# A change to a kernel

A Trainium2 kernel in raw Bass. Each change is traced through the code before it is run; then its result is given, and at the end why.

## The inputs

From the reference program:

~~~python
D_MODEL = 1024
BATCH = 1
SEQ = 512
DEPTH = 2
DEC_BATCH = 8
DEC_SEQ = 8
PAST_LEN = 4096
PAGE_SIZE = 128
POOL_WIDTH = D_MODEL // 2
POOL_WINDOWS = (2, 4, 8, 16)
POOL_GROUPS = len(POOL_WINDOWS)
POOL_GROUP_DIM = POOL_WIDTH // POOL_GROUPS
POOL_BUF = max(POOL_WINDOWS) - 1
RET_WIDTH = D_MODEL - POOL_WIDTH
RET_HEADS = 4
RET_HEAD_DIM = RET_WIDTH // RET_HEADS
RET_CHUNK = 128
ROPE_BASE = 10000.0
IN_WIDTH = POOL_WIDTH + 4 * RET_WIDTH
N_EXPERT_GROUPS = 4
EXPERTS_PER_GROUP = 4
N_EXPERTS = N_EXPERT_GROUPS * EXPERTS_PER_GROUP
EXPERT_TOP_K = 2
D_EXPERT = D_MODEL // 4
RMS_EPS = 1e-6
GN_EPS = 1e-5
kernel_name = "hybrid_pool_retention_hmoe_step"
_drawn_inputs = setup_inputs
def setup_inputs(seed: int = 0) -> dict:
    key = jax.random.key(seed)
    ks = jax.random.split(key, 20)
    f32 = jnp.float32
    nrm = lambda k, s, sc: jax.random.normal(k, s, f32) * sc
    return {
        "x_prompt": nrm(ks[0], (BATCH, SEQ, D_MODEL), 1.0),
        "x_sample": nrm(ks[1], (DEC_BATCH, DEC_SEQ, D_MODEL), 1.0),
        "cache_pool": nrm(ks[2], (DEPTH, DEC_BATCH, POOL_BUF, POOL_WIDTH), 1.0),
        "state_ret": nrm(ks[3], (DEPTH, DEC_BATCH, RET_HEADS, RET_HEAD_DIM, RET_HEAD_DIM), 0.5),
        "norm_mix": 1.0 + nrm(ks[4], (DEPTH, D_MODEL), 0.02),
        "w_in": nrm(ks[5], (DEPTH, D_MODEL, IN_WIDTH), D_MODEL ** -0.5),
        "w_pool": nrm(ks[6], (DEPTH, POOL_GROUPS, POOL_GROUP_DIM, POOL_GROUP_DIM), POOL_GROUP_DIM ** -0.5),
        "pool_scale": 1.0 + nrm(ks[7], (DEPTH, POOL_WIDTH), 0.1),
        "ret_gn": 1.0 + nrm(ks[8], (DEPTH, RET_WIDTH), 0.02),
        "w_out": nrm(ks[9], (DEPTH, D_MODEL, D_MODEL), D_MODEL ** -0.5),
        "norm_ffn": 1.0 + nrm(ks[10], (DEPTH, D_MODEL), 0.02),
        "w_router_group": nrm(ks[11], (DEPTH, D_MODEL, N_EXPERT_GROUPS), D_MODEL ** -0.5),
        "b_router_group": nrm(ks[12], (DEPTH, N_EXPERT_GROUPS), 0.01),
        "w_router_expert": nrm(ks[13], (DEPTH, D_MODEL, N_EXPERTS), D_MODEL ** -0.5),
        "b_router_expert": nrm(ks[14], (DEPTH, N_EXPERTS), 0.01),
        "w_gate": nrm(ks[15], (DEPTH, N_EXPERTS, D_MODEL, D_EXPERT), D_MODEL ** -0.5),
        "w_up": nrm(ks[16], (DEPTH, N_EXPERTS, D_MODEL, D_EXPERT), D_MODEL ** -0.5),
        "w_down": nrm(ks[17], (DEPTH, N_EXPERTS, D_EXPERT, D_MODEL), D_EXPERT ** -0.5),
        "norm_final": 1.0 + nrm(ks[18], (D_MODEL,), 0.02),
    }
def setup_inputs(seed=0):
    import zlib
    import numpy as np
    out = dict(_drawn_inputs(seed))
    spreads = {}
    factors = {'ret_gn': 3.214, 'b_router_group': 2.782, 'b_router_expert': 11.819, 'norm_final': 8.385}
    for name, (base, spread) in spreads.items():
        noise = np.random.default_rng([zlib.crc32(name.encode()), seed]).standard_normal(out[name].shape)
        drawn = base * np.exp(spread * noise) if base else spread * noise
        out[name] = __import__('jax').numpy.asarray(drawn.astype(out[name].dtype))
    for name, factor in factors.items():
        out[name] = (out[name] * factor).astype(out[name].dtype)
    return out
~~~

## The kernel

This version passes the check below. Parts that the changes do not touch are left out, as marked.

~~~python
from contextlib import ExitStack
import numpy as np
import concourse.bass as bass
from concourse import mybir
ALU = mybir.AluOpType
ACT = mybir.ActivationFunctionType
AX = mybir.AxisListType
F32 = mybir.dt.float32
F32R = mybir.dt.float32r
BF16 = mybir.dt.bfloat16
I32 = mybir.dt.int32
U32 = mybir.dt.uint32
P = 128
D = 1024
SEQ, DECB, DECS, PAST = 512, 8, 8, 4096
NL = 2
KC = D // P
NT = 5
LAST = NT - 1
NSAMP = DECB * DECS
# ... lines 21 to 24 left out
BUF = 15
# ... lines 26 to 49 left out
def constant_tables():
# ... lines 51 to 55 left out
    pos[:, LAST] = PAST + p % DECS
# ... lines 57 to 71 left out
    def kdecay_sample(first):
        late = np.where(np.arange(NH) >= first, f(DECS), f(0))[None]
        return np.exp(((DECS - 1.0 - (p % DECS)).astype(f)[:, None] - late) * log_g[None]) * scale
# ... lines 75 to 77 left out
    seq_mask = (p[:, None] // DECS == np.arange(DECB)[None]) & (p[:, None] < NSAMP)
    valid = np.ones((P, NT), f)
    valid[NSAMP:, LAST] = 0
    parts = {
        "ident": np.eye(P), "inv": np.broadcast_to(invc[None], (P, NH, 16)),
        "cos": np.cos(ang), "sin": np.sin(ang), "nsin": -np.sin(ang),
        "decay": np.stack([decay(P), decay(DECS)], 1),
        "cosT": np.concatenate([np.cos(ang)[:, :LAST]] * 2, 2).transpose(2, 1, 0),
        "sinT": np.concatenate([np.sin(ang)[:, :LAST], -np.sin(ang)[:, :LAST]], 2).transpose(2, 1, 0),
        "gneps": np.stack([row_eps(P), by_half(row_eps(DECS))], 1),
# ... lines 88 to 92 left out
        "quarters": p[:, None] % 32 == np.arange(20)[None],
# ... lines 94 to 106 left out
    chunk = np.exp(f(P) * log_g), np.exp(f(DECS) * log_g)
    return at, np.concatenate(cols, 1).astype(f), tri.astype(f), chunk
def build(nc, a, o):
# ... lines 110 to 114 left out
    with ctx:
# ... lines 116 to 121 left out
        def tile(name, shape, dt=F32, off=None):
            size = int(np.prod(shape[1:])) * (2 if dt == BF16 else 4)
            return nc.alloc_sbuf_tensor_at(name, shape, dt, offset=place(size) if off is None else off)
# ... lines 125 to 133 left out
        cpT = tile("cpT", [P, NH, DECB * BUF], off=gn_at + 2048)
        wr_padded = tile("wr", [P, KC * 20 + 12])
        wr = wr_padded[:, 0:KC * 20].rearrange("p (k n) -> p k n", k=KC)
# ... lines 137 to 144 left out
        wgu = [tile(f"wgu{s}", [P, KC, 2 * F], off=slot_at[s]) for s in range(3)]
        wdn = [tile(f"wdn{s}", [P, 2, D], off=slot_at[s] + 16 * 1024) for s in range(3)]
        gul = [tile(f"gul{s}", [P, KC, 2 * F], F32R, off=slot_at[s]) for s in range(3)]
        dnl = [tile(f"dnl{s}", [P, 2, D], F32R, off=slot_at[s] + 16 * 1024) for s in range(3)]
        z = tile("z", [P, NT, 4, PW], off=shared)
        x_in = tile("x_in", [P, KC, SEQ + NSAMP], off=shared)
        raw = [tile(f"raw{i}", [P, PW], off=shared + 40 * 1024 + 2048 * i) for i in range(RAW)]
        region = place(40 * 1024)
# ... lines 153 to 159 stand in the diff
        hgTh = tile("hgTh", [P, KC, P], F32R, off=region + 4096 * 6)
        hgTl = tile("hgTl", [P, KC, P], F32R, off=region + 4096 * 7)
        act = tile("act", [P, F], off=region + 4096 * 9)
        actTh = tile("actTh", [P, 2, P], F32R, off=region + 4096 * 9 + 1024)
        actTl = tile("actTl", [P, 2, P], F32R, off=region + 4096 * 9 + 2048)
        endTh = tile("endTh", [P, 2, P], F32R, off=region + 4096)
        endTl = tile("endTl", [P, 2, P], F32R, off=region + 4096 + 1024)
        pidx = tile("pidx", [P, NT * NE], U32, off=region + 4096 * 9 + 3072)
        tidx = tile("tidx", [P, NT * NE], U32, off=region + 4096 * 9 + 3072 + 320)
        tmpf = tile("tmpf", [P, NT * NE], off=region + 4096 * 9 + 3072 + 640)
        rowidx = tile("rowidx", [P, 2, NE], U32)
        tab = region + 4096 * 3
# ... lines 172 to 182 left out
        hgT = tile("hgT", [P, KC, P], off=region + 4096 * 6)
        actT = tile("actT", [P, 2, P], off=region + 4096 * 9 + 1024)
# ... lines 185 to 201 left out
        lg = route("lg", [P, NT, 20])
        gd = route("gd", [P, NT, 4])
        gds = route("gds", [P, NT, 4])
        brms = route("brms", [P, NT, 20])
# ... lines 206 to 210 left out
        both = route("both", [P, 2, NT, NE], BF16)
# ... lines 212 to 237 left out
        still = tile("still", [P, P], BF16)
        s0_at = [place(4096) for i in range(2)]
        s0 = [tile(f"s0{h}", [P, DECB, P], off=(s0_at + [region + 20 * 1024, region + 24 * 1024])[h]) for h in range(NH)]
        s0_end = [tile(f"s0_end{h}", [P, DECB, P], off=s0_at[h]) for h in range(LATE)]
        kv_end = tile("kv_end", [P, 2 * LATE, P], off=region + 32 * 1024)
        s_out = [s0[2], tile("s_out3", [P, DECB, P], off=region + 32 * 1024)]
# ... lines 244 to 263 left out
        gu3_at, dn3_at = (s0_at[0], d_at), (gn_at, region + 4096 * 8)
# ... lines 265 to 269 left out
        ps = [twin[i // 2][:, i % 2, :] for i in range(8)]
        xn_d = nc.dram_tensor("xn_d", (SEQ + NSAMP, D), F32).ap()
        y_d = nc.dram_tensor("y_d", (2 * TOK, D), F32).ap()
        kv_d = nc.dram_tensor("kv_d", (NSAMP, 2 * LATE, P), F32).ap()
        def sem(name):
            return ctx.enter_context(nc.semaphore(name))
        cst_ld = sem("cst_ld"); row_ld = [sem(f"row_ld{t}") for t in range(NT)]; gain_ld = sem("gain_ld"); gcol_ld = sem("gcol_ld")
        small_ld = sem("small_ld"); raw_ld = [sem(f"raw_ld{i}") for i in range(RAW)]
        s0_ld = [sem(f"s0_ld{h}") for h in range(NH)]; gu_ld = [[sem(f"gu_ld{s}_{h}") for h in range(2)] for s in range(3)]
        dn_ld = [[sem(f"dn_ld{s}_{k}") for k in range(2)] for s in range(3)]
        gu3_ld = [sem(f"gu3_ld{h}") for h in range(2)]; dn3_ld = [sem(f"dn3_ld{k}") for k in range(2)]
        gat = [sem(f"gat{i}") for i in range(3)]
# ... lines 282 to 289 stand in the diff
        xmm = sem("xmm"); xw = sem("xw"); xw_part = sem("xw_part"); z_part = sem("z_part"); z_sum = sem("z_sum"); sg_done = sem("sg_done")
        ut_done = sem("ut_done"); uT_done = sem("uT_done"); win_done = sem("win_done"); d_done = sem("d_done")
        yp_done = sem("yp_done"); phi = sem("phi"); plo = sem("plo")
        rope = sem("rope"); kd_done = sem("kd_done"); qk_tr = sem("qk_tr"); qk_ev = sem("qk_ev")
        sc_mm = sem("sc_mm"); sc_ev = sem("sc_ev"); o_mm = sem("o_mm"); kv_mm = sem("kv_mm");         st_ready = sem("st_ready"); gn_st = sem("gn_st"); gn_rt = sem("gn_rt")
        gn_free = sem("gn_free"); on_done = sem("on_done"); on_tr = sem("on_tr"); ohi = sem("ohi"); olo = sem("olo")
        vb_done = sem("vb_done"); skv_mm = sem("skv_mm"); s_new = sem("s_new"); s_late = sem("s_late"); qm_done = sem("qm_done"); lgq_mm = sem("lgq_mm"); lgq_out = sem("lgq_out")
        names_p = sem("names_p"); names_b = sem("names_b"); rstd_done = sem("rstd_done"); lg_mm = sem("lg_mm"); exp_out = sem("exp_out")
        xg_done = sem("xg_done")
        taken_done = sem("taken_done"); pos_mm = sem("pos_mm")
        tab_ready = sem("tab_ready"); tab_mm = sem("tab_mm"); tidx_done = sem("tidx_done"); most_done = sem("most_done")
        ghi = sem("ghi"); glo = sem("glo"); gpe = sem("gpe")
        dhi = sem("dhi"); dlo = sem("dlo"); dpe = sem("dpe")
        t_mm = sem("t_mm"); hg_hi = sem("hg_hi"); hg_lo = sem("hg_lo"); silu_done = sem("silu_done")
        act_done = sem("act_done"); at_mm = sem("at_mm"); at_hi = sem("at_hi"); at_lo = sem("at_lo")
        yA = sem("yA"); yV = sem("yV")
        comb = sem("comb"); gdiag_done = sem("gdiag_done"); sum_mm = sem("sum_mm")
        ov = [{k: sem(f"ov{L}_{k}") for k in ("ld", "g", "t", "h", "gu", "s", "a", "at", "aT", "d", "y", "sc")}
              for L in range(NL)]
        dve_chain = sem("dve_chain"); pool_chain = sem("pool_chain")
        def c(name, *shape):
            v = cst[:, at[name][0]:at[name][1]]
            if len(shape) == 1:
                return v.rearrange("p (a b) -> p a b", a=shape[0])
            if len(shape) == 2:
                return v.rearrange("p (a b c) -> p a b c", a=shape[0], b=shape[1])
            return v
# ... lines 317 to 326 left out
        def own_queries(h, half):
            return qm[:, h // 2, 2 * (h % 2) + half, :].rearrange("p (b s) -> p b s", s=40)[:, :, 0:DECS]
# ... lines 329 to 344 left out
        def tokens(t):
            return NSAMP if t == LAST else P
# ... lines 347 to 358 left out
        def ffn_hi_done(L):
            return 15 * L + KC
        def ffn_lo_done(L):
            return 15 * L + KC + 1
        def squares(i):
            return 16 * NL + i + 1
        def summed(t):
            return twin[BY_PE[t][0] // 2][0:tokens(t), :, :].rearrange("p a b -> p (a b)")
# ... lines 367 to 375 left out
        def x_there(eng, L, t):
            if L:
                eng.wait_ge(comb, COMBS * (L - 1) + (6, 7, 8, 10, 11)[t])
            else:
                eng.wait_ge(row_ld[t], 16)
                eng.wait_ge(ready0, 4)
# ... lines 382 to 462 left out
        def _(sp):
# ... lines 464 to 468 left out
            def load_gain(n):
                if n:
                    sp.wait_ge(xn_done, 5 * n)
# ... lines 472 to 497 left out
            def overflow(L):
# ... lines 499 to 501 left out
                with sp.If(n > P):
# ... lines 503 to 511 left out
                    for t in range(NT):
                        sp.dma_start(back[t][0:tokens(t), :], y_d[t * P:t * P + tokens(t), :]).then_inc(v["ld"], 16)
                with sp.Else():
                    sp.wait_ge(most_done, L + 1)
            def pool_tables(L):
                if L:
                    sp.wait_ge(comb, COMBS * L)
                sp.dma_start(cpT[:, :, :], a["pool_cols"][L]).then_inc(small_ld, 16)
                sp.dma_start(wpool[:, :, :], a["w_pool"][L]).then_inc(small_ld, 16)
                sp.dma_start(pscale[:, :], a["pool_scale"][L]).then_inc(small_ld, 16)
            def late_tables(L):
                there = small_ld if L else cst_ld
# ... lines 524 to 530 stand in the diff
                sp.wait_ge(dpe, 2 * (NE * L + NE - 2))
                for t in range(NT):
                    sp.dma_start(back[t][0:tokens(t), :], y_d[t * P:t * P + tokens(t), :]).then_inc(gu3_ld[0] if t == 1 else early_ld[min(t, 1)], 16)
            def late_rows(L, t):
                dst = back[LAST][NSAMP:P, :] if t == LAST and L + 1 == NL else term(t, 1)[0:tokens(t), :]
                sp.dma_start(dst, y_d[TOK + t * P:TOK + t * P + tokens(t), :]).then_inc(row_ld[t], 16)
            def store_states(L):
                for h in range(LATE):
                    sp.wait_ge(s_new, LATE * L + h + 1)
# ... lines 540 to 567 left out
            for L in range(NL):
                for s in range(RAW, WIN_STEPS):
# ... lines 570 to 579 left out
                    if s == 20:
                        for t in (3, LAST):
                            z_there(sp, L, 0, t)
                        sp.dma_start(o["new_pool_prompt"][L, 0], unat[P - BUF:P, 3, :]).then_inc(upool_st, 16)
                        sp.dma_start(o["new_pool_sample"][L, :, BUF - DECS:BUF, :], unat[0:NSAMP, LAST, :]).then_inc(upool_st, 16)
# ... lines 585 to 606 left out
                sp.wait_ge(lg_mm, 3 * (L + 1))
# ... lines 608 to 641 left out
                        load_raw(L + 1, s)
                overflow(L)
                for s in range(3):
                    sp.wait_ge(y_sc[s], 16 * EUSES[s] * (L + 1))
                for i, t in enumerate(FINAL if L + 1 == NL else range(NT)):
                    late_rows(L, t)
                    if i == 1 and L + 1 < NL:
                        for s in range(RAW, EARLY[L + 1]):
# ... lines 650 to 657 stand in the diff
        @block.gpsimd
        def _(pool):
            chain = [0]
            def link(ins):
                chain[0] += 1
                ins.then_inc(pool_chain, 1)
                pool.wait_ge(pool_chain, chain[0])
            pool.memset(eps[:, 0:1], EPS_RMS).then_inc(ready0, 1)
            pool.memset(eps[:, 1:2], EPS_GN).then_inc(ready0, 1)
            pool.memset(uT[:, :], 0.0).then_inc(ready0, 1)
            def rotate(L, t, qk):
# ... lines 669 to 675 left out
                last = pool.tensor_tensor(v, ropA[:, :, :, :], ropB[:, :, :, :], ALU.add)
# ... lines 677 to 681 left out
            def rotate_turned(L, h):
# ... lines 683 to 688 left out
                link(pool.tensor_tensor(v, turnA[:, :], turnB[:, :], ALU.add))
            def window(L, g):
# ... lines 691 to 694 left out
                for r in range(g + 1):
# ... lines 696 to 698 left out
                    pool.tensor_tensor(dst[:, lo:UW], src[:, lo:UW], src[:, lo - n:UW - n], ALU.add).then_inc(win_done, 1)
# ... lines 700 to 720 left out
            for L in range(NL):
# ... lines 722 to 748 left out
                for h in range(NH):
                    for half in range(2):
                        last = pool.tensor_copy(own_queries(h, half), qT[:, h, 32 * half:32 * half + 32].rearrange("p (b s) -> p b s", s=DECS))
# ... lines 752 to 763 left out
                for half in range(2):
                    cols = slice(512 * half, 512 * half + 512)
                    pool.wait_ge(xw, 15 * L + NT * (1 + half) + NT)
                    if half == 0:
                        pool.wait_ge(sq_done, 16 * L + 2 * NT)
                    else:
                        pool.wait_ge(sq_done, 16 * L + 3 * NT + 1)
                    pool.tensor_tensor(xn[1][LAST][0:NSAMP, cols], x[0:NSAMP, LAST, cols], gain[0:NSAMP, cols], ALU.mult).then_inc(xg_done, 1)
                pool.wait_ge(lg_mm, 3 * (L + 1))
# ... lines 773 to 816 left out
        def o_hi(eng, L, t):
            eng.wait_ge(on_tr, NT * L + t + 1)
            eng.activation(hT[:, NH:KC, hi_cols(t)], heads(ps[B_ON[t % 2]][:, :])[:, :, 0:tokens(t)], ACT.Copy).then_inc(ohi, 1)
        @block.scalar
        def _(sc):
# ... lines 822 to 824 left out
            def mix_square(L, t):
                x_there(sc, L, t)
                sc.activation(xn[0][t][:, :], x[:, t, :], ACT.Square, accum_out=ss[:, t:t + 1]).then_inc(sq_done, 1)
            def mix_root(L):
                sc.wait_ge(sq_done, 16 * L + NT)
                sc.activation(rms[:, :], ss[:, :], ACT.Sqrt, bias=eps[:, 0:1], scale=1.0 / D).then_inc(rms_done, 1)
            def mix_hi(L, t, halves=range(2)):
                for half in halves:
                    i = 2 * t + half
                    sc.wait_ge(tr_done, 20 * L - 10 + i + 1)
                    sc.activation(hT[:, 4 * half:4 * half + 4, hi_cols(t)],
                                  tr_bank(0, i).rearrange("p (k c) -> p k c", k=4)[:, :, 0:tokens(t)], ACT.Copy).then_inc(hi_done, 1)
            def ffn_square(L, t, half):
# ... lines 838 to 840 left out
                cols = slice(512 * half, 512 * half + 512)
                sc.activation(xn[1][t][:, cols], x[:, t, cols], ACT.Square, accum_out=(ss, ss2)[half][:, t:t + 1]).then_inc(sq_done, 1)
            def ffn_first_half(L):
                sc.wait_ge(sq_done, 16 * L + 2 * NT)
                sc.activation(ssb[:, :], ss[:, :], ACT.Identity, bias=eps[:, 0:1], scale=1.0 / D).then_inc(sq_done, 1)
            def ffn_root(L, t):
                sc.wait_ge(sq_done, 16 * L + 2 * NT + t + 2)
                sc.activation(rms[:, t:t + 1], ss2[:, t:t + 1], ACT.Sqrt, bias=ssb[:, t:t + 1], scale=1.0 / D).then_inc(rms_done, 1)
            def ffn_rows(L, t):
# ... lines 850 to 856 stand in the diff
                n = tokens(t)
                sc.dma_start(xn_d[t * P:t * P + n, :], xn[1][t][0:n, :]).then_inc(xn_st, 16)
            def scaled_rows(L):
                sc.wait_ge(xg_done, 2 * (L + 1))
                sc.wait_ge(rstd_done, 2 * L + 2)
                sc.activation(xn[1][LAST][0:NSAMP, :], xn[1][LAST][0:NSAMP, :], ACT.Copy, scale=rstd[0:NSAMP, LAST:NT]).then_inc(xn_done, 1)
            def late_state(L, h, n):
                sc.wait_ge(skv_mm, 6 * L + LATE_STEPS.index((h, n)) + 1)
# ... lines 865 to 875 left out
            def last_root(i):
                t = FINAL[i]
                n = tokens(t)
                if t in BY_PE:
                    sc.wait_ge(sum_mm, list(BY_PE).index(t) + 1)
                    sc.activation(xn[0][t][0:n, :], summed(t), ACT.Square, accum_out=ss[0:n, t:t + 1]).then_inc(sq_done, 1)
                else:
                    sc.wait_ge(comb, comb_at(t))
                    sc.activation(xn[0][t][:, :], x[:, t, :], ACT.Square, accum_out=ss[:, t:t + 1]).then_inc(sq_done, 1)
                sc.wait_ge(sq_done, squares(i))
                sc.activation(rms[0:n, t:t + 1], ss[0:n, t:t + 1], ACT.Sqrt, bias=eps[0:n, 0:1], scale=1.0 / D).then_inc(rms_done, 1)
# ... lines 887 to 925 left out
            def dn_hi(L, e, s, n, ks=range(2)):
                X = NE * L + e
                for k in ks:
# ... lines 929 to 936 left out
            def rows_hi(L, e, halves=range(2)):
                for half in halves:
                    ks = slice(4 * half, 4 * half + 4)
                    if first(e) and half == 0:
                        sc.wait_ge(t_mm, rows_turned(L, e, 0) - 1)
                        sc.activation(hgTh[:, 0:2, :], ps[3][:, 0:2 * P].rearrange("p (k c) -> p k c", k=2), ACT.Copy).then_inc(hg_hi, 1)
                        ks = slice(2, 4)
                    sc.wait_ge(t_mm, rows_turned(L, e, half))
                    sc.activation(hgTh[:, ks, :], ps[1 + half][:, :].rearrange("p (k c) -> p k c", k=4)[:, ks.start - 4 * half:, :],
# ... lines 946 to 986 left out
                sc.activation(samp[:, :, 1:16], cpT[:, g, :].rearrange("p (b s) -> p b s", b=DECB), ACT.Copy).then_inc(uT_done, 1)
                sc.wait_ge(ut_done, NH * L + g + 1)
                sc.activation(uT[:, 16:16 + SEQ], ps[6][:, :], ACT.Copy).then_inc(uT_done, 1)
                sc.activation(samp[:, :, 16:24], ps[7][:, 0:NSAMP].rearrange("p (b s) -> p b s", b=DECB), ACT.Copy).then_inc(uT_done, 1)
            def pool_hi(L, g):
                sc.wait_ge(small_ld, 96 * L + 64)
                sc.wait_ge(yp_done, NH * L + g + 1)
                sc.activation(hP[:, g, 0:SEQ], ps[6][:, :], ACT.Copy, scale=pscale[:, g:g + 1]).then_inc(phi, 1)
# ... lines 995 to 1001 stand in the diff
                if t == LAST:
                    sc.activation(qT[:, :, :], heads(ps[B_Q][:, :]), ACT.Copy).then_inc(qk_ev, 1)
                sc.activation(kT[:, :, :], heads(ps[B_K][:, :]), ACT.Copy).then_inc(qk_ev, 1)
            def key_decay(L, t):
                sc.wait_ge(rope, NT * L + t + 1)
                if t >= 2:
                    sc.wait_ge(kv_mm, LAST * L + t - 1)
                for h in range(NH):
# ... lines 1010 to 1016 left out
            def first_hi(k):
                raw_there(sc, 0, k)
                sc.activation(hT[:, k, 0:SEQ + NSAMP], x_in[:, k, :], ACT.Copy).then_inc(hi_done, 1)
            sc.dma_start(raw[0][:, :], a["w_in"][0, 0:P, 0:PW]).then_inc(raw_ld[0], 16)
            sc.wait_ge(ready0, 4)
            for L in range(NL):
                if L == 0:
# ... lines 1024 to 1026 left out
                    sc.wait_ge(hi_done, 1)
# ... lines 1028 to 1088 left out
                for t in range(LAST):
                    if t >= 2:
                        logits_out(L, t - 2)
                    ffn_square(L, t, 1)
                    ffn_root(L, t)
                    if t:
                        xn_out(L, t - 1)
                    ffn_rows(L, t)
                xn_out(L, 3)
# ... lines 1098 to 1103 stand in the diff
                table(ACT.Exp)
                sc.wait_ge(taken_done, 2 * L + 2)
                sc.activation(name_p[:, :, :], both[:, :, :, :].rearrange("p k t e -> p (k t) e"), ACT.Copy,
                              scale=c("pair", 2 * NT)[:, 0, 0:1]).then_inc(names_p, 1)
                gu_hi(L, 0, 0, 0)
                late_state(L, 2, 0)
                late_state(L, 3, 0)
                sc.wait_ge(most_done, L + 1)
                sc.activation(gex[:, :, :], gds[:, :, :], ACT.Exp).then_inc(exp_out, 1)
# ... lines 1113 to 1149 left out
            def last_store(i):
                t = FINAL[i]
                sc.wait_ge(xn_done, NT * NL + i + 1)
# ... lines 1153 to 1178 left out
        def _(pe):
            def transposes(L, n, t, halves=range(2)):
                for half in halves:
                    i = 2 * t + half
                    if n:
                        if half == 0 and t >= 2:
                            pe.wait_ge(lo_done, ffn_lo_done(L) + t - 1)
                        if half and t:
                            pe.wait_ge(hi_done, ffn_hi_done(L) + t)
                    elif i >= 3:
                        pe.wait_ge(lo_done, mix_lo_done(L) + i - 2)
# ... lines 1190 to 1201 left out
            def idle_turns(bank, n):
                for _ in range(n):
                    pe.matmul(ps[bank][:, :], still[:, :], over(still[:, :], 4), start=True, stop=True)
# ... lines 1205 to 1208 left out
            def rows_t(s, sem, pair=False):
                for half in range(2):
# ... lines 1211 to 1216 left out
                    if half or sem is t_mm:
                        last.then_inc(sem, 1)
# ... lines 1219 to 1305 left out
            def first_block(s):
                pe.wait_ge(hi_done, s + 1)
                if s:
                    pe.wait_ge(lo_done, s + 2)
# ... lines 1310 to 1315 left out
                pe.wait_ge(lo_done, 1)
# ... lines 1317 to 1321 left out
                pe.wait_ge(lo_done, 2)
# ... lines 1323 to 1325 left out
            def first_tile(L):
# ... lines 1327 to 1331 left out
                pe.wait_ge(hi_done, mix_hi_done(L) + 1)
# ... lines 1333 to 1337 left out
                pe.wait_ge(lo_done, mix_lo_done(L) + 1)
# ... lines 1339 to 1362 left out
            def wout_mm(L, i, t):
# ... lines 1364 to 1367 left out
                if i in (0, 4, 12):
                    wout_bank(L, m)
                if i == 8:
                    pe.wait_ge(olo, NT * L + t + 1)
                h, l = (hP, lP) if k < NH else (hT, lT)
                done = i in XMM_STEPS
                last = tile_mm(pe, ps[B_W[m]][:, :], h[:, k, :], l[:, k, :], wh[S % SPL][:, :], wl[S % SPL][:, :], t, i in (0, 4, 12), done)
                if done:
# ... lines 1376 to 1390 stand in the diff
                    pe.wait_ge(xw, 15 * L + 2 * NT + 2)
                pe.wait_ge(hi_done, ffn_hi_done(L) + t + 1)
                pe.wait_ge(lo_done, ffn_lo_done(L) + t + 1)
                for k in range(KC):
                    q = 32 * (k % 4)
                    last = pe.matmul(ps[7][q:q + 32, t * P:(t + 1) * P], wr_padded[:, 20 * k:20 * k + 32], xT[:, k, t * P:(t + 1) * P],
# ... lines 1397 to 1405 stand in the diff
                if t == 0:
                    pe.wait_ge(plo, 8 * (L + 1))
                else:
                    pe.wait_ge(sc_ev, NT * L + t)
                if t >= 2:
                    pe.wait_ge(st_ready, LAST * L + t - 1)
                if t == LAST:
                    for h in range(NH):
# ... lines 1414 to 1417 left out
            def scores(L, t):
                pe.wait_ge(qk_ev, keys_there(L, t))
                n = tokens(t)
# ... lines 1421 to 1442 left out
            def sample_heads(L, hp):
# ... lines 1444 to 1451 left out
                quarters = [(h, half) for h in (2 * hp, 2 * hp + 1) for half in range(2)]
# ... lines 1453 to 1455 left out
                for h, half in quarters:
                    pe.matmul(out(h, half), scT[0][:, h, 32 * half:32 * half + 32], zq(LAST, "v")[:, h * P:(h + 1) * P], start=True, stop=False)
                for b in range(4):
                    for h, half in quarters:
# ... lines 1460 to 1478 left out
            def own_rows(t):
                n = tokens(t)
                for half in range(2):
                    pe.matmul(ps[BY_PE[t][half]][0:n, :], ident[0:n, 0:n], x[0:n, t, 512 * half:512 * half + 512], start=True, stop=False)
            def gated_rows(t, k, done):
                n = tokens(t)
                for half in range(2):
                    last = pe.matmul(ps[BY_PE[t][half]][0:n, :], gdiag[:, list(BY_PE).index(t), k, 0:n], term(t, k)[:, 512 * half:512 * half + 512],
# ... lines 1487 to 1493 stand in the diff
                    mix_rows(L, 0, (0,))
                    idle_turns(0, 3)
                    first_tile(L)
                    for t in range(1, LAST):
                        pe.wait_ge(lo_done, mix_lo_done(L) + 2 * t + 1)
                        for s in range(EARLY[L]):
                            if t + 1 == LAST and s + 1 == EARLY[L]:
                                pe.wait_ge(lo_done, mix_lo_done(L) + 2 * LAST + 1)
# ... lines 1502 to 1507 left out
                    pe.wait_ge(lo_done, mix_lo_done(L) + 2 * NT)
# ... lines 1509 to 1548 left out
                        sample_heads(L, 1)
                    if i == 5:
                        on_t(pe, L, 0)
                        on_t(pe, L, 1)
                    if i == 6:
                        on_t(pe, L, 2)
                        on_t(pe, L, 3)
                    if i == 7:
                        on_t(pe, L, LAST)
# ... lines 1558 to 1578 stand in the diff
                for u in range(NT):
                    pe.matmul(ps[1][:, u * NE:(NT + 1) * NE], tri[:, P:2 * P], over(taken[:, u, :], NT + 1 - u), start=(u == 0), stop=False)
                for u in range(NT):
                    last = pe.matmul(ps[1][:, u * NE:(u + 1) * NE], tri[:, 0:P], taken[:, u, :], start=False, stop=(u == NT - 1))
                last.then_inc(pos_mm, 1)
                late_new(L, 2, 0)
                pe.wait_ge(names_p, L + 1)
                pe.wait_ge(names_b, 2 * L + 1)
                for i in range(2 * NT):
# ... lines 1588 to 1596 left out
                idle_turns(3, 1)
# ... lines 1598 to 1602 left out
                idle_turns(0, 4)
# ... lines 1604 to 1633 left out
                if L + 1 < NL:
                    end_state(L, 0)
                    end_state(L, 1)
                    idle_turns(0, 4)
# ... lines 1638 to 1645 left out
            idle_turns(B_END[NL - 1][0][0], 4)
            pe.wait_ge(row_ld[3], 16 + 16 * NL)
            gated_rows(3, 1, True)
            idle_turns(B_END[NL - 1][0][0], 4)
# ... lines 1650 to 1652 left out
        def o_lo(ve, L, t):
            ve.wait_ge(ohi, NT * L + t + 1)
            low, cols = lo_part(hT, lT, t)
            ve.tensor_tensor(low[:, NH:KC, cols], heads(ps[B_ON[t % 2]][:, :])[:, :, 0:tokens(t)], hT[:, NH:KC, hi_cols(t)].bitcast(F32),
                             ALU.subtract).then_inc(olo, 1)
        def x_add(ve, L, n, t):
# ... lines 1659 to 1661 left out
            v = x[0:tokens(t), t, half * 512:(half + 1) * 512]
            if t == LAST:
                ve.tensor_tensor(v, v, ps[B_W[m]][NSAMP:P, :], ALU.add).then_inc(xw_part, 1)
                ve.wait_ge(xw_part, 3 * L + n + 1)
            ve.tensor_tensor(v, v, ps[B_W[m]][0:tokens(t), :], ALU.add).then_inc(xw, 1)
        def routing(ve, L, link, gu_lo, rank_tiles):
# ... lines 1668 to 1671 left out
            G = lg[:, :, 0:4]
# ... lines 1673 to 1679 left out
            link(ve.tensor_tensor(of_two[:, :, EPG:], taken, padded[:, :, EPG - 1:EPG - 1 + NE], ALU.add))
            link(ve.tensor_tensor(of_four[:, :, :], of_two[:, :, EPG:], of_two[:, :, EPG - 2:EPG - 2 + NE], ALU.add))
# ... lines 1682 to 1689 left out
            with nc.allow_low_precision(reason="whole numbers: exact below 256, and none above 127 comes below 128"):
                link(ve.tensor_reduce(place_b[:, :, :].rearrange("p i j -> p (i j)"), by_pick, AX.X, ALU.add))
# ... lines 1692 to 1696 left out
            link(ve.tensor_reduce(place_of[:, :], by_pick, AX.X, ALU.add))
            ve.wait_ge(tab_mm, L + 1)
            for w in range(2):
                last = ve.tensor_scalar(rowidx[:, w, :].rearrange("p (j g) -> p g j", g=NG), ps[2][:, w * NE:(w + 1) * NE].rearrange("p (g j) -> p g j", g=NG),
                                        float(NO_ROW), None, ALU.add)
            last.then_inc(tidx_done, 1)
            ve.tensor_tensor(gd[:, :, :], G, wide(col(0), 4), ALU.subtract)
            link(ve.tensor_tensor(picked[:, :, :, :], both[:, :, :, :], over(lg[:, :, 4:20], 2), ALU.mult))
            link(ve.tensor_reduce(small[:, 1:3, :].rearrange("p k t -> p (k t)"), by_pick, AX.X, ALU.add))
# ... lines 1706 to 1711 left out
            ve.tensor_reduce(col(8), gex[:, :, :], AX.X, ALU.add)
            link(ve.tensor_tensor(col(9), col(6), col(7), ALU.add))
# ... lines 1714 to 1717 left out
        def later_turns(ve, v):
# ... lines 1719 to 1724 left out
            link(ve.tensor_reduce(turn1[:, :], reached[:, :, :], AX.X, ALU.add))
            link(ve.tensor_scalar(in_turn[:, :], turn1[:, :], -float(P), float(P), ALU.mult, ALU.add))
            link(ve.tensor_tensor(in_turn[:, :], in_turn[:, :], place_of[:, :], ALU.add))
# ... lines 1728 to 1738 left out
            link(ve.scalar_tensor_tensor(out=rows, in0=byslot[:, :, 1, :], scalar=float(P), in1=rows, op0=ALU.mult, op1=ALU.add))
            link(ve.scalar_tensor_tensor(out=rows, in0=rows, scalar=-float(P), in1=empty, op0=ALU.add, op1=ALU.add))
# ... lines 1741 to 1744 left out
            for turn in range(NT):
                one_turn = slice(turn * NE, (turn + 1) * NE)
                last = ve.tensor_tensor(tidx[:, one_turn].rearrange("p (j g) -> p g j", g=NG), small_tab[:, one_turn].rearrange("p (g j) -> p g j", g=NG),
                                        tmpf[:, one_turn].rearrange("p (g j) -> p g j", g=NG), ALU.add)
            last.then_inc(v["a"], 1)
        @block.vector
        def _(ve):
# ... lines 1752 to 1756 left out
            def mix_lo(L, t, halves=range(2)):
                for half in halves:
                    i = 2 * t + half
                    ve.wait_ge(hi_done, mix_hi_done(L) + i + 1)
                    ks = slice(4 * half, 4 * half + 4)
                    low, cols = lo_part(hT, lT, t)
                    ve.tensor_tensor(low[:, ks, cols], tr_bank(0, i).rearrange("p (k c) -> p k c", k=4)[:, :, 0:tokens(t)],
                                     hT[:, ks, hi_cols(t)].bitcast(F32), ALU.subtract).then_inc(lo_done, 1)
            def first_lo(k):
                if k:
                    ve.wait_ge(hi_done, k + 1)
                last = ve.tensor_tensor(hT[:, k, LO_LAST], x_in[:, k, HI_LAST], hT[:, k, HI_LAST].bitcast(F32), ALU.subtract)
                if k == 0:
                    last.then_inc(lo_done, 1)
                    w_lo(0, 0)
                ve.tensor_tensor(lT[:, k, 0:SEQ], x_in[:, k, 0:SEQ], hT[:, k, 0:SEQ].bitcast(F32), ALU.subtract).then_inc(lo_done, 1)
            def mix_scale(L):
                ve.wait_ge(rms_done, 6 * L + 1)
# ... lines 1775 to 1777 left out
            def ffn_rows(L, t):
                ve.wait_ge(tr_done, 20 * L + 2 * t + 2)
                ve.tensor_copy(xT[:, 4:8, t * P:(t + 1) * P], tr_bank(1, 2 * t + 1).rearrange("p (k c) -> p k c", k=4)).then_inc(lo_done, 1)
            def ffn_scale(L, t):
                ve.wait_ge(rms_done, 6 * L + 2 + t)
# ... lines 1783 to 1788 left out
            def xn_rows(L, t):
                if t == 0:
                    ve.wait_ge(gain_ld, 64 * L + 16)
                ve.scalar_tensor_tensor(out=xn[1][t][:, :], in0=x[:, t, :], scalar=rstd[:, t:t + 1], in1=gain[:, :],
                                        op0=ALU.mult, op1=ALU.mult).then_inc(xn_done, 1)
            def bias_scale(L, tiles):
                n = tiles.stop - tiles.start
                return ve.tensor_tensor(brms[:, tiles, :], over(rbias[:, :], n), rms[:, tiles].unsqueeze(2).to_broadcast([P, n, 20]), ALU.mult)
            def rank_tiles(L, tiles):
                n = tiles.stop - tiles.start
                ve.wait_ge(lg_mm, 3 * L + (1 if tiles.stop < NT else 2))
# ... lines 1800 to 1808 stand in the diff
                wide = [P, 5 * n, 4, 4]
                link(ve.tensor_tensor(duel[:, rows, :, :], by_four.unsqueeze(3).to_broadcast(wide), over(by_four, 4, 2), ALU.subtract))
                link(ve.tensor_tensor(duel[:, rows, :, :], duel[:, rows, :, :], over(c("tie", 4), 5 * n), ALU.is_ge))
                return ve.tensor_reduce(rank[:, tiles, :].rearrange("p t (r a) -> p (t r) a", a=4), duel[:, rows, :, :], AX.X, ALU.add)
            def last_norm():
                ve.wait_ge(gain_ld, 64 * (NL - 1) + 32)
                by_ve = [t for t in FINAL if t not in BY_PE]
                late_sum(NL - 1, by_ve[0], 1)
                late_sum(NL - 1, by_ve[1], 2)
                for i, t in enumerate(FINAL):
                    if i == 1:
                        late_sum(NL - 1, by_ve[2], 3)
                    n = tokens(t)
                    ve.wait_ge(rms_done, 6 * NL + i + 1)
                    link(ve.reciprocal(rstd[0:n, t:t + 1], rms[0:n, t:t + 1]))
                    ve.scalar_tensor_tensor(out=xn[0][t][0:n, :], in0=summed(t) if t in BY_PE else x[:, t, :], scalar=rstd[0:n, t:t + 1],
                                            in1=gain[0:n, :], op0=ALU.mult, op1=ALU.mult).then_inc(xn_done, 1)
# ... lines 1826 to 1837 left out
            def dn_lo(L, e, s, ks=range(2)):
                for k in ks:
                    ve.wait_ge(dhi, (NE * L + e) * 2 + (k + 1))
                    ve.tensor_tensor(dn_chunk(dnl, dnl3, e, s, k), dn_chunk(wdn, wdn3, e, s, k), dn_split(e, k)[:, :].bitcast(F32), ALU.subtract).then_inc(dlo, 1)
            def rows_lo(L, e):
                for half in range(2):
                    ks = slice(4 * half, 4 * half + 4)
                    if first(e) and half == 0:
# ... lines 1846 to 1848 left out
                        ks = slice(2, 4)
                    ve.wait_ge(hg_hi, rows_split(L, e, half))
                    ve.tensor_tensor(hgTl[:, ks, :], ps[1 + half][:, :].rearrange("p (k c) -> p k c", k=4)[:, ks.start - 4 * half:, :],
                                     hgTh[:, ks, :].bitcast(F32), ALU.subtract).then_inc(hg_lo, 1)
# ... lines 1853 to 1859 left out
            def expert(L, e, s, n):
# ... lines 1861 to 1874 left out
                    gu_lo(L, e + 1, (s + 1) % 3, range(ahead_of_act, 4))
                if not first(e) and not final(e):
                    y_evac(L, e - 1, (s + 2) % 3, n[0])
                ve.wait_ge(at_hi, X + 1)
                high, low = at_split(e)
                ve.tensor_tensor(low[:, :, :], ps[5][:, 0:F].rearrange("p (k c) -> p k c", k=2), high[:, :, :].bitcast(F32),
                                 ALU.subtract).then_inc(at_lo, 1)
                if final(e):
# ... lines 1883 to 1889 stand in the diff
            ve.memset(on[LAST][NSAMP:P, :, :], 0.0)
            def z_evac(L, g, tiles):
                for t in tiles:
                    m = 5 * g + t
                    ve.wait_ge(zmm, 25 * L + m + 1)
                    dst = unat[:, t, :] if g == 0 else z[:, t, g - 1, :]
                    if g == 1:
                        ve.tensor_copy(dst, ps[m % ZB][:, :]).then_inc(zfree[m % ZB], 1)
                    else:
                        ve.tensor_scalar(dst, ps[m % ZB][:, :], rstd[:, t:t + 1], None, ALU.mult).then_inc(zfree[m % ZB], 1)
            def z_last(L, g):
# ... lines 1901 to 1903 left out
                ve.scalar_tensor_tensor(out=dst, in0=ps[m % ZB][NSAMP:P, :], scalar=rstd[0:NSAMP, LAST:NT], in1=dst,
                                        op0=ALU.mult, op1=ALU.add).then_inc(zfree[m % ZB] if g < 4 else z_sum, 1)
# ... lines 1906 to 1926 left out
            def first_term(L, t):
                n = tokens(t)
                return ve.scalar_tensor_tensor(out=back[t][0:n, :], in0=back[t][0:n, :], scalar=pgate[0:n, 0, t:t + 1], in1=x[0:n, t, :],
                                               op0=ALU.mult, op1=ALU.add)
# ... lines 1931 to 1933 left out
            def late_sum(L, t, first_done, cols=slice(0, D)):
                n = tokens(t)
                ve.wait_ge(row_ld[t], 16 + 16 * (L + 1))
                ve.wait_ge(comb, COMBS * L + first_done)
                ve.scalar_tensor_tensor(out=x[0:n, t, cols], in0=term(t, 1)[0:n, cols], scalar=pgate[0:n, 1, t:t + 1], in1=back[t][0:n, cols],
                                        op0=ALU.mult, op1=ALU.add).then_inc(comb, 1)
# ... lines 1940 to 1943 left out
            def group_stats(L, t):
# ... lines 1945 to 1952 left out
                ve.scalar_tensor_tensor(out=gnv[:, :], in0=c("gneps", 2)[:, int(t == LAST), :], scalar=msq[:, t:t + 1], in1=mv[:, :, 1],
                                        op0=ALU.mult, op1=ALU.add).then_inc(gn_st, 1)
            def state(L, t):
# ... lines 1956 to 1958 left out
                for h in range(NH):
                    if t == 0:
                        last = ve.tensor_copy(st[:, h, :], ps[B_KV][:, h * P:(h + 1) * P])
                    else:
                        last = ve.scalar_tensor_tensor(out=st[:, h, :], in0=st[:, h, :], scalar=float(chunk_decay[0][h]),
                                                       in1=ps[B_KV][:, h * P:(h + 1) * P], op0=ALU.mult, op1=ALU.add)
                last.then_inc(st_ready, 1)
                ve.wait_ge(st_ready, LAST * L + t + 1)
            def group_norm(L, t):
# ... lines 1968 to 1970 left out
                for h in range(NH):
# ... lines 1972 to 1975 left out
                    last = ve.tensor_scalar(on[t][0:tokens(t), h, :], bank[rows, i * P:(i + 1) * P], mv[rows, i, 0:1], gnrs[rows, i:i + 1],
                                            ALU.subtract, ALU.mult)
                last.then_inc(gn_free, 1)
            def gated(L, t):
# ... lines 1980 to 1982 left out
                n = tokens(t)
                ve.tensor_tensor(on[t][0:n, :, :], on[t][0:n, :, :], heads(zq(t, "g"))[0:n, :, :], ALU.mult).then_inc(on_done, 1)
            def sample_state(L, h):
                ve.wait_ge(skv_mm, 6 * L + 4 + h + 1)
                for n in range(2):
                    v = s0_end[h][:, 4 * n:4 * n + 4, :]
                    last = ve.scalar_tensor_tensor(out=v, in0=v, scalar=float(chunk_decay[1][h]),
                                                   in1=ps[B_END[L][h][n]][:, :].rearrange("p (b e) -> p b e", b=4), op0=ALU.mult, op1=ALU.add)
                last.then_inc(s_new, 1)
            ve.wait_ge(ready0, 4)
            for L in range(NL):
# ... lines 1994 to 2013 left out
                else:
                    ve.wait_ge(gcol_ld, 16)
                    raw_there(ve, 0, 0)
                    ve.tensor_copy(hT[:, 0, 0:SEQ + NSAMP], x_in[:, 0, :]).then_inc(hi_done, 1)
                    ve.wait_ge(hi_done, 1)
# ... lines 2019 to 2078 left out
                ve.tensor_tensor(wr[:, :, :], wr[:, :, :], gcol[:, 1, L, :].unsqueeze(2).to_broadcast([P, KC, 20]), ALU.mult)
                ve.memset(lg[NSAMP:P, LAST, :], 0.0)
# ... lines 2081 to 2124 left out
_INS = ["x_prompt", "x_sample", "cache_pool", "state_ret", "norm_mix", "w_in", "w_pool", "pool_scale", "ret_gn", "w_out",
        "norm_ffn", "w_router_group", "b_router_group", "w_router_expert", "b_router_expert", "w_gate", "w_up", "w_down",
        "norm_final"]
_OUTS = [("y_prompt", (1, SEQ, D)), ("y_sample", (DECB, DECS, D)), ("new_pool_prompt", (NL, 1, BUF, PW)),
         ("new_ret_prompt", (NL, P, NH, P)), ("new_pool_sample", (NL, DECB, BUF, PW)), ("new_ret_sample", (NL, NH, P, DECB, P))]
def kernel(**inputs):
# ... lines 2131 to 2137 left out
    host.update(cst=cst, tri=tri.astype(ml_dtypes.bfloat16))
# ... lines 2139 to 2146 left out
    caches = host["cache_pool"].reshape(NL, DECB * BUF, NH, P)
# ... lines 2148 to 2165 left out
~~~

## The check

Each version is built for the chip and then run in the instruction-level simulator with its race detector on. The run must end, and the outputs must be finite and agree with the reference within bounds. A version can fail by a data race, a semaphore race, a deadlock, NaN or inf, wrong values, a read of memory that it has not written, or a refusal by the build. The simulator fills memory that was never written with NaN and refuses most reads of bytes that still belong to an earlier tile. The race detector takes semaphore waits and drains, with what follows from them, as order. Queue order serves between TensorE's matmuls and transposes, except in the row-tile case below; on another engine it does not order a compute instruction's write after an earlier compute instruction's read, whatever the distance. It also counts as data races, when nothing orders them, two engines on one PSUM bank and 32-partition quadrant, reads included; two matmuls from different row tiles of one tiling mode into one bank and quadrant; and two Pool instructions in which different Q7 cores both read or both write the same 16 partitions, the cores being counted from each operand's start partition. A wait on an engine's compute instruction covers its earlier compute instructions. Most reads of SBUF or PSUM bytes last written under another tensor's name are refused, padding included.

## Change 1, to the kernel above

~~~diff
--- before.py
+++ after.py
@@ -153,7 +153,7 @@
         hT = tile("hT", [P, KC, TOK], F32R, off=region)
         lT = tile("lT", [P, KC, TOK], F32R, off=region + 20 * 1024)
         xT = tile("xT", [P, KC, TOK], off=region)
-        lgq = tile("lgq", [P, 3, P], off=region + 28 * 1024)
+        lgq = tile("lgq", [P, LAST, P], off=region + 28 * 1024)
         qm = tile("qm", [P, 2, 4, 160], off=region)
         hg = [tile(f"hg{i}", [P, D], off=region + 4096 * i) for i in range(3)]
         y = [tile(f"y{i}", [P, D], off=region + 4096 * (3 + i)) for i in range(3)]
@@ -282,8 +282,7 @@
         early_ld = [sem("early_ld0"), sem("early_ld1")]
         xn_st = sem("xn_st"); upool_st = sem("upool_st"); st_st = sem("st_st")
         s0_st = sem("s0_st"); late_st = sem("late_st"); y_sc = [sem(f"y_sc{i}") for i in range(3)]
-        out_st = sem("out_st")
-        ready0 = sem("ready0"); sq_done = sem("sq_done"); rms_done = sem("rms_done"); xn_done = sem("xn_done")
+        ready0 = sem("ready0"); still_set = sem("still_set"); sq_done = sem("sq_done"); rms_done = sem("rms_done"); xn_done = sem("xn_done")
         tr_done = sem("tr_done"); hi_done = sem("hi_done"); lo_done = sem("lo_done")
         whi = sem("whi"); wlo = sem("wlo"); wpe = sem("wpe"); zmm = sem("zmm")
         zfree = [sem(f"zfree{i}") for i in range(ZB)]
@@ -524,7 +523,7 @@
                 sp.dma_start(gnrow[:, :], a["ret_gn"][L].partition_broadcast(P)).then_inc(there, 16)
                 sp.dma_start(wr[:, :, :], a["w_router"][L]).then_inc(there, 16)
                 sp.dma_start(rbias[:, :], a["b_router"][L].partition_broadcast(P)).then_inc(there, 16)
-                sp.dma_start(o["new_pool_sample"][L, :, 0:BUF - DECS, :], a["cache_pool"][L, :, DECS:BUF, :]).then_inc(out_st, 16)
+                sp.dma_start(o["new_pool_sample"][L, :, 0:BUF - DECS, :], a["cache_pool"][L, :, DECS:BUF, :]).then_inc(upool_st, 16)
             def early_rows(L):
                 for e in range(NE - 7, NE - 4):
                     sp.wait_ge(y_sc[e % 3], 16 * (EUSES[e % 3] * L + e // 3 + 1))
@@ -650,8 +649,7 @@
                             load_raw(L + 1, s)
             sp.wait_ge(row_ld[FINAL[-1]], 16 + 16 * NL)
             store_states(NL - 1)
-            sp.wait_ge(out_st, 16 * NL)
-            sp.wait_ge(upool_st, 32 * NL)
+            sp.wait_ge(upool_st, 48 * NL)
             sp.wait_ge(st_st, 16 * NL)
             sp.wait_ge(s0_st, 16 * LATE * NL)
             sp.wait_ge(late_st, 64 * NL)
@@ -850,7 +848,7 @@
                 sc.wait_ge(tr_done, 20 * L + 2 * t + 1)
                 sc.activation(xT[:, 0:4, t * P:(t + 1) * P], tr_bank(1, 2 * t).rearrange("p (k c) -> p k c", k=4), ACT.Copy).then_inc(hi_done, 1)
             def logits_out(L, t):
-                sc.wait_ge(lgq_mm, 3 * L + t + 1)
+                sc.wait_ge(lgq_mm, LAST * L + t + 1)
                 sc.activation(lgq[:, t, :], ps[7][:, t * P:(t + 1) * P], ACT.Copy).then_inc(lgq_out, 1)
             def xn_out(L, t):
                 sc.wait_ge(xn_done, NT * L + t + 1)
@@ -995,7 +993,7 @@
                 sc.activation(hP[:, g, HI_LAST], ps[7][:, 0:NSAMP], ACT.Copy, scale=pscale[:, g:g + 1]).then_inc(phi, 1)
             def qk_evac(L, t):
                 if t == 0:
-                    sc.wait_ge(upool_st, 32 * (L + 1))
+                    sc.wait_ge(upool_st, 48 * (L + 1))
                 else:
                     sc.wait_ge(sc_mm, NT * L + t)
                 sc.wait_ge(qk_tr, NT * L + t + 1)
@@ -1098,6 +1096,7 @@
                 logits_out(L, 2)
                 ffn_square(L, LAST, 1)
                 ffn_rows(L, LAST)
+                logits_out(L, 3)
                 ffn_root(L, LAST)
                 scaled_rows(L)
                 xn_out(L, LAST)
@@ -1376,15 +1375,12 @@
                     last.then_inc(xmm, 1)
                 elif t == LAST:
                     last.then_inc(wpe, 1)
-            def logits(L, t, ks=range(KC)):
-                out = ps[1][:, 0:20] if t == 3 else ps[7][0:NSAMP, 0:20]
-                pe.wait_ge(hi_done, ffn_hi_done(L) + t + 1)
-                for k in ks:
-                    if k == 4:
-                        pe.wait_ge(lo_done, ffn_lo_done(L) + t + 1)
-                    last = pe.matmul(out, xT[:, k, t * P:t * P + tokens(t)], wr[:, k, :], start=(k == 0), stop=(k == KC - 1))
-                if ks[-1] == KC - 1:
-                    last.then_inc(lg_mm, 1)
+            def last_logits(L):
+                pe.wait_ge(hi_done, ffn_hi_done(L) + NT)
+                pe.wait_ge(lo_done, ffn_lo_done(L) + NT)
+                for k in range(KC):
+                    last = pe.matmul(ps[7][0:NSAMP, 0:20], xT[:, k, LAST * P:LAST * P + NSAMP], wr[:, k, :], start=(k == 0), stop=(k == KC - 1))
+                last.then_inc(lg_mm, 1)
             def quarter_logits(L, t):
                 if t == 0:
                     pe.wait_ge(wlo, W_STEPS * L + WIN_STEPS + 12)
@@ -1397,9 +1393,10 @@
                                      start=(k < 4), stop=(k >= 4))
                 last.then_inc(lgq_mm, 1)
             def sum_logits(L, t):
-                pe.wait_ge(lgq_out, 3 * L + t + 1)
-                last = pe.matmul(ps[0][:, 20 * t:20 * t + 20], lgq[:, t, :], c("quarters"), start=True, stop=True)
-                if t == 2:
+                pe.wait_ge(lgq_out, LAST * L + t + 1)
+                out = ps[0][:, 20 * t:20 * t + 20] if t < 3 else ps[1][:, 0:20]
+                last = pe.matmul(out, lgq[:, t, :], c("quarters"), start=True, stop=True)
+                if t >= 2:
                     last.then_inc(lg_mm, 1)
             def qk_t(L, t):
                 pe.wait_ge(rope, NT * L + t + 1)
@@ -1487,7 +1484,7 @@
                                      start=False, stop=done)
                 if done:
                     last.then_inc(sum_mm, 1)
-            pe.wait_ge(ready0, 4)
+            pe.wait_ge(still_set, 1)
             idle_turns(7, 11)
             for L in range(NL):
                 if L:
@@ -1558,21 +1555,21 @@
                 for t in range(NT):
                     for i in range(2 * KC - SPL, 2 * KC - 2):
                         wout_mm(L, i, t)
+                    if t >= 3:
+                        sum_logits(L, t - 3)
                     wout_mm(L, 2 * KC - 2, t)
                     wout_mm(L, 2 * KC - 1, t)
-                    if t >= 2:
-                        quarter_logits(L, t - 2)
                     if t:
                         ffn_rows(L, t - 1)
                     if t >= 2:
-                        sum_logits(L, t - 2)
-                idle_turns(3, 2)
+                        quarter_logits(L, t - 2)
+                idle_turns(3, 1)
                 ffn_rows(L, LAST)
-                logits(L, 3, range(4))
+                sum_logits(L, 2)
+                quarter_logits(L, 3)
                 idle_turns(3, 1)
-                logits(L, 3, range(4, KC))
-                idle_turns(3, 1)
-                logits(L, LAST)
+                last_logits(L)
+                sum_logits(L, 3)
                 late_old(L, 2, 0)
                 idle_turns(3, 2)
                 pe.wait_ge(taken_done, 2 * L + 1)
@@ -1800,9 +1797,9 @@
                 if tiles.stop < NT:
                     last = ve.tensor_tensor(lg[:, tiles, :], ps[0][:, 0:20 * n].rearrange("p (t n) -> p t n", n=20), brms[:, tiles, :], ALU.add)
                 else:
-                    ve.tensor_tensor(lg[:, 3, :], ps[1][:, 0:20], brms[:, 3, :], ALU.add)
+                    ve.tensor_tensor(lg[0:NSAMP, LAST, :], ps[7][0:NSAMP, 0:20], brms[0:NSAMP, LAST, :], ALU.add)
                     ve.wait_ge(lg_mm, 3 * L + 3)
-                    last = ve.tensor_tensor(lg[0:NSAMP, LAST, :], ps[7][0:NSAMP, 0:20], brms[0:NSAMP, LAST, :], ALU.add)
+                    last = ve.tensor_tensor(lg[:, 3, :], ps[1][:, 0:20], brms[:, 3, :], ALU.add)
                 link(last)
                 by_four = lg[:, tiles, :].rearrange("p t (r a) -> p (t r) a", a=4)
                 rows = slice(5 * tiles.start, 5 * tiles.stop)
@@ -1883,7 +1880,7 @@
                     dn_lo(L, e, s, (1,))
                     y_evac(L, e - 1, (s + 2) % 3, n[0])
                     early_sum(L, 1)
-            ve.memset(still[:, :], 0.0)
+            ve.memset(still[:, :], 0.0).then_inc(still_set, 1)
             ve.memset(wr_padded[:, KC * 20:KC * 20 + 12], 0.0)
             ve.memset(msq[:, LAST:NT], 1.0)
             ve.memset(x[NSAMP:P, LAST, :], 0.0).then_inc(ready0, 1)
~~~

### Trace

1. The hunks in order.
 - `lgq` grows from `[P, 3, P]` to `[P, LAST, P]` at `region + 28 * 1024`, which is 1536 to 2048 bytes per partition.
 - `out_st` goes and `still_set` comes.
 - The cache row copy now increments `upool_st`.
 - The final SP wait becomes `48 * NL`.
 - `logits_out` waits `LAST * L + t + 1` on `lgq_mm`.
 - `qk_evac` waits `48 * (L + 1)`.
 - Scalar gains `logits_out(L, 3)` between `ffn_rows(L, LAST)` and `ffn_root(L, LAST)`.
 - `logits` becomes `last_logits`, which writes `ps[7][0:NSAMP, 0:20]`. `sum_logits` takes t=3 into `ps[1][:, 0:20]`.
 - PE's first wait becomes `still_set`.
 - The PE loop order changes: `sum_logits` moves ahead, and `quarter_logits(L, 3)` and `sum_logits(L, 3)` are added.
 - `rank_tiles` swaps its two reads, and the `still` memset increments `still_set`.

2. `lgq` size. It spans region bytes 28672 to 30720. The neighbours printed are `s0[3]` at 24 to 28 KiB and `kv_end` from 32 KiB, neither of which is touched. `hgTl` at 28 KiB already overlapped the first 1536 bytes, and it is written for the experts, after routing. `xT` has KC * TOK * 4 bytes; with 640 columns it ends at 20 KiB. Each `lgq[:, t, :]` is written whole by `logits_out` before `sum_logits` reads it. No fault appears here.

3. `still_set`. Does PE lose an order that `ready0` gave? The first PE work, `idle_turns(7, 11)`, reads only `still`, whose memset carries the increment. `wr_padded`'s 12 pad columns are set by the Vector engine in its next memset. `quarter_logits` reads them only after `pe.wait_ge(lo_done, ...)`, which later Vector instructions raise, and a wait covers earlier instructions of that engine. `on[LAST]` and `x` tails are reached likewise through `on_done` or `xw`. The Pool memsets of `uT` and `eps` precede everything that Scalar and Vector do after their own `ready0` waits. Closed.

4. `upool_st`. Per layer the increments are 16 from `late_tables` and two of 16 at `s == 20`, so 48. For L=0 `qk_evac` waits 48, for L=1 it waits 96, and the end waits 96. Could a layer-1 increment stand in for a layer-0 one? `late_tables(1)` reloads `wr`, which layer-0 routing uses, and `pool_tables(1)` waits `COMBS`; the call sites are left out, so this is not settled line by line. With both layers' totals equal to the thresholds, nothing printed contradicts it.

5. Counts of the logits semaphores. `lgq_mm` rises four times a layer (quarters 0 to 3), `lgq_out` four times, and waits run 4L+1 to 4L+4. For L=1, t=3 the value is 8, reached exactly. `lg_mm` on PE: `sum_logits(2)` gives 3L+1, `last_logits` 3L+2, `sum_logits(3)` 3L+3. `rank_tiles` reads `ps[7]` after 2 and `ps[1]` after 3, matching. Pool and SP still wait `3 * (L + 1)`. These agree.

6. Deadlock through the added Scalar step? `logits_out(L, 3)` waits `lgq_mm` 4L+4. PE reaches `quarter_logits(L, 3)` after `ffn_rows(L, LAST)`, whose printed waits are on tile 3 and earlier, and after `sum_logits(L, 2)`, which waits `lgq_out` 4L+3 from `logits_out(L, 2)`, earlier on Scalar. `quarter_logits(L, 3)` needs `hi_done` of tile 3, earlier still. No cycle.

7. Bank 7, quarter against copy-out. At t=3 PE issues `sum_logits(0)`, then `quarter_logits(1)`: `lgq_out` 4L+1 means the copy of tile 0 is finished. At t=4 `sum_logits(1)` precedes `quarter_logits(2)`. After the loop `sum_logits(2)` waits 4L+3, then `quarter_logits(3)` writes `ps[7][q:q + 32, 384:512]`. Every quarter write follows the previous Scalar read of the bank. These pairs are ordered.

8. Bank 7, the last write. Following `quarter_logits(L, 3)` PE issues `idle_turns(3, 1)`, then `last_logits(L)`. Its waits are `hi_done >= ffn_hi_done(L) + NT` and `lo_done >= ffn_lo_done(L) + NT`. For L=0 the first is 8 + 5 = 13. Eight first-step increments plus five `ffn_rows` make 13, so the thirteenth is Scalar's `ffn_rows(L, LAST)`. Scalar's next instruction is `logits_out(L, 3)`, which reads `ps[7][:, 384:512]`, all 128 partitions, once `lgq_mm` is 4. Does any wait put that read before the `last_logits` write to `ps[7][0:64, 0:20]`? The `hi_done` increment belongs to the instruction before the read and does not cover it. `lo_done` comes from Vector's `ffn_rows`, which waits on `tr_done` only. The wait `lgq_out >= 4L + 4` stands in `sum_logits(L, 3)`, issued after `last_logits`. The idle turn on bank 3 waits on nothing. Nothing orders the two.

9. Do the disjoint columns matter? Columns 0 to 19 and 384 to 511 are different bytes, but both lie in bank 7 and both touch quadrants 0 and 1. The Trainium skill (PSUM — Partial Sum Buffer) says that two engines on the same bank and quadrant collide even at disjoint columns, and that the hardware neither arbitrates nor stalls. The check counts this as a data race.

10. Was it closed earlier? Formerly `logits(L, LAST)` came after `sum_logits(L, 2)`, which waited for all three copies, so bank 7 had no reader left. Tile 3 now adds a fourth reader, and the removed `logits(L, 3)` used `ps[1]` instead.

11. `ps[1]`: `sum_logits(3)` writes 20 columns with `lgq` and the `quarters` table, 128 by 20, legal, and Vector reads it behind `lg_mm` 3L+3. `late_old`'s banks are left out.

12. Weighing. The semaphore merging and counts hold on the printed lines. The PE write by `last_logits` beside Scalar's `logits_out(L, 3)` in bank 7 is unordered already in layer 0, and an order-based detector sees it whatever the timing. The values could still be right in the simulator, so the forecast is a data race reported on PSUM bank 7.

Verdict before the run: it fails with a data race (chance of passing: 4 in 100).

### Result

The version failed with a data race.

~~~text
PsumBankConflict: PSUM bank conflict (core 0): PE WRITE(ps3) and the earlier Activation READ(ps3) both use PSUM bank 7, partitions 0-31, and nothing orders them: the earlier instruction is Activation instruction #176 and engine PE is only synchronized with Activation instructions through #175.
Prior Instruction I-2104 : ACT Activation wait:S[lgq_mm]>=4 out=[dt.float32@lgq_88_set+384:[[512, 128], [1, 128]]] in=[dt.float32@ps3_set+896:[[1024, 128], [1, 128]], 0, 1, 0] func=ActivationFunctionType.Copy  update:S[lgq_out]++1
Current Instruction I-4909 :  PE Matmult wait:S[lo_done]>=14 out=[dt.float32@ps3_set+512:[[1024, 64], [1, 20]]] in=[dt.float32@wr_57_set:[[172, 128], [1, 20]], dt.float32@xT_87_set+512:[[5120, 128], [1, 64]]] start_tensor_calc=True stop_tensor_calc=False tile_size=(128, 64) tile_position=(0, 0) 
~~~

## Why change 1 failed

Another version passed the same check. Against the failing version:

~~~diff
--- before.py
+++ after.py
@@ -1379,7 +1379,7 @@
                 pe.wait_ge(hi_done, ffn_hi_done(L) + NT)
                 pe.wait_ge(lo_done, ffn_lo_done(L) + NT)
                 for k in range(KC):
-                    last = pe.matmul(ps[7][0:NSAMP, 0:20], xT[:, k, LAST * P:LAST * P + NSAMP], wr[:, k, :], start=(k == 0), stop=(k == KC - 1))
+                    last = pe.matmul(ps[2][0:NSAMP, 0:20], xT[:, k, LAST * P:LAST * P + NSAMP], wr[:, k, :], start=(k == 0), stop=(k == KC - 1))
                 last.then_inc(lg_mm, 1)
             def quarter_logits(L, t):
                 if t == 0:
@@ -1797,7 +1797,7 @@
                 if tiles.stop < NT:
                     last = ve.tensor_tensor(lg[:, tiles, :], ps[0][:, 0:20 * n].rearrange("p (t n) -> p t n", n=20), brms[:, tiles, :], ALU.add)
                 else:
-                    ve.tensor_tensor(lg[0:NSAMP, LAST, :], ps[7][0:NSAMP, 0:20], brms[0:NSAMP, LAST, :], ALU.add)
+                    ve.tensor_tensor(lg[0:NSAMP, LAST, :], ps[2][0:NSAMP, 0:20], brms[0:NSAMP, LAST, :], ALU.add)
                     ve.wait_ge(lg_mm, 3 * L + 3)
                     last = ve.tensor_tensor(lg[:, 3, :], ps[1][:, 0:20], brms[:, 3, :], ALU.add)
                 link(last)
~~~

`last_logits` writes `ps[7][0:NSAMP, 0:20]` while Scalar's new `logits_out(L, 3)` may still read `ps[7][:, t * P:(t + 1) * P]`. For L=0 the PE waits are `hi_done` at 8 + 5 = 13 and `lo_done` at 9 + 5 = 14, the `lo_done>=14` of I-4909. The thirteenth `hi_done` comes from Scalar's `ffn_rows(L, LAST)`, the instruction just before the copy. Hence the message: synchronized through #175, while the read is #176. The wait that covers the copy, `lgq_out` at `LAST * L + t + 1`, stands in `sum_logits(L, 3)`, issued after `last_logits`.

The kernel before the change put the same write after `sum_logits(L, 2)`, which waited for all three copies; no Scalar copy out of bank 7 was then left, and Vector's read of the bank waited for the write through `lg_mm`.

The repair moves the write and Vector's matching read, `ps[7][0:NSAMP, 0:20]`, to `ps[2]`. No bank is shared with the copy any longer, so the pair is cured, not silenced.

The deciding rule comes from the message and the PSUM page: two engines on one bank and quadrant conflict even at disjoint columns (0 to 19 against 384 to 511). The page says trn2 raises `PSUM_COLLISION` and mostly returns wrong data to the reader. A chip is exposed whenever the two overlap in time; not run.

The trace in hindsight. Step 8 decided it: the `hi_done` increment belongs to the instruction before the read, and the message's #175 and #176 show exactly that; steps 9 and 10 supply the bank rule and the lost protection. Step 2 is incomplete in "The neighbours printed are": `lT` at `region + 20 * 1024` with 640 columns (the message's 5120 = 8 * 640) spans 20 to 40 KiB and covers `lgq`. It does no harm: `lgq` (28672 to 30720) lies inside row k = 3 of `lT` (28160 to 30720). `wout_mm`, which still runs for later tiles after the first `logits_out`, takes `lT` only for `k >= NH`, from byte 30720 on. The input projection's reads of row 3 are issued on PE before the `quarter_logits` that `logits_out` waits for. Step 4 rested on left-out call sites, and step 11 left `late_old`'s banks open; the passing version, which keeps those lines, settles both for the simulator only.

To carry over. When a change adds a further reader of a PSUM bank, find the next access to that bank by another engine and check that something that covers that reader, such as a wait on its own completion semaphore or on a later compute instruction of its engine, is issued before it; an increment from the instruction just ahead of the read does not cover it, and disjoint columns do not help.
